# Starting the forget-attention half of the output projection earlier, with staged weight splits and bias splits moved around it

A Trainium2 kernel in raw Bass, reviewed for correctness before it was run.

## The reference

~~~python
import jax, jax.numpy as jnp
from jax import lax
import numpy as np
D_MODEL = 1024
BATCH = 1
SEQ = 512
DEPTH = 1
CHUNK = 64
N_FOX_HEADS = 8
N_SB_HEADS = 8
HEAD_DIM = D_MODEL // (N_FOX_HEADS + N_SB_HEADS)
FOX_WIDTH = N_FOX_HEADS * HEAD_DIM
SB_WIDTH = N_SB_HEADS * HEAD_DIM
MIX_WIDTH = FOX_WIDTH + SB_WIDTH
PROJ_DIM = 3 * FOX_WIDTH + N_FOX_HEADS + 3 * SB_WIDTH
Q_BLOCK = 128
N_EXPERTS = 32
TOP_K = 4
D_FF = D_MODEL
SWIGLU_LIMIT = 7.0
SWIGLU_ALPHA = 1.702
MOE_BLOCK = 128
RMS_EPS = 1e-5
kernel_name = "hymba_fox_stickbreaking_moe_block"
def _rmsnorm(x, g):
    xf = x.astype(jnp.float32)
    y = xf * lax.rsqrt(jnp.mean(xf * xf, axis=-1, keepdims=True) + RMS_EPS)
    return (y * g.astype(jnp.float32)).astype(x.dtype)
def _to_heads(t, n_heads):
    b, s, _ = t.shape
    return t.reshape(b, s, n_heads, HEAD_DIM).transpose(0, 2, 1, 3).astype(jnp.float32)
def _from_heads(t):
    b, h, s, d = t.shape
    return t.transpose(0, 2, 1, 3).reshape(b, s, h * d)
def _forgetting_attention(q, k, v, c):
    seq = q.shape[2]
    scale = HEAD_DIM ** -0.5
    outs = []
    for i in range(seq // Q_BLOCK):
        q0, q1 = i * Q_BLOCK, (i + 1) * Q_BLOCK
        s = jnp.einsum('bhqd,bhkd->bhqk', q[:, :, q0:q1], k[:, :, :q1]) * scale
        s = s + c[:, :, q0:q1, None] - c[:, :, None, :q1]
        causal = jnp.arange(q0, q1)[:, None] >= jnp.arange(q1)[None, :]
        p = jax.nn.softmax(jnp.where(causal, s, -jnp.inf), axis=-1)
        outs.append(jnp.einsum('bhqk,bhkd->bhqd', p, v[:, :, :q1]))
    return jnp.concatenate(outs, axis=2)
def _stick_breaking_attention(q, k, v):
    seq = q.shape[2]
    scale = HEAD_DIM ** -0.5
    outs = []
    for i in range(seq // Q_BLOCK):
        q0, q1 = i * Q_BLOCK, (i + 1) * Q_BLOCK
        z = jnp.einsum('bhqd,bhkd->bhqk', q[:, :, q0:q1], k[:, :, :q1]) * scale
        strict = jnp.arange(q0, q1)[:, None] > jnp.arange(q1)[None, :]
        log_1mb = jnp.where(strict, jax.nn.log_sigmoid(-z), 0.0)
        suffix = lax.cumsum(log_1mb, axis=3, reverse=True) - log_1mb
        log_a = jnp.where(strict, jax.nn.log_sigmoid(z) + suffix, -jnp.inf)
        outs.append(jnp.einsum('bhqk,bhkd->bhqd', jnp.exp(log_a), v[:, :, :q1]))
    return jnp.concatenate(outs, axis=2)
def _moe(h, w_router, b_router, w1, b1, w2, b2):
    b, s, d = h.shape
    n_tok = b * s
    t = h.reshape(n_tok, d)
    logits = (t @ w_router + b_router).astype(jnp.float32)
    top_v, top_i = lax.top_k(logits, TOP_K)
    top_w = jax.nn.softmax(top_v, axis=-1)
    n_asg = n_tok * TOP_K
    flat_e = top_i.reshape(n_asg).astype(jnp.int32)
    flat_tok = jnp.arange(n_asg, dtype=jnp.int32) // TOP_K
    flat_w = top_w.reshape(n_asg)
    order = jnp.argsort(flat_e)
    se, stok, sw = flat_e[order], flat_tok[order], flat_w[order]
    counts = jnp.zeros((N_EXPERTS,), jnp.int32).at[flat_e].add(1)
    start = jnp.cumsum(counts) - counts
    padded = (counts + MOE_BLOCK - 1) // MOE_BLOCK * MOE_BLOCK
    pend = jnp.cumsum(padded)
    pstart = pend - padded
    dest = pstart[se] + jnp.arange(n_asg, dtype=jnp.int32) - start[se]
    n_blocks = -(-n_asg // MOE_BLOCK) + N_EXPERTS
    n_rows = n_blocks * MOE_BLOCK
    tok_pad = jnp.full((n_rows,), n_tok, jnp.int32).at[dest].set(stok)
    w_pad = jnp.zeros((n_rows,), jnp.float32).at[dest].set(sw)
    block_e = jnp.minimum(
        jnp.searchsorted(pend, jnp.arange(n_blocks, dtype=jnp.int32) * MOE_BLOCK, side='right'),
        N_EXPERTS - 1).astype(jnp.int32)
    t_pad = jnp.concatenate([t, jnp.zeros((1, d), t.dtype)], axis=0)
    xb = t_pad[tok_pad].reshape(n_blocks, MOE_BLOCK, d)
    def expert_rows(args):
        xe, e = args
        hh = xe @ w1[e] + b1[e]
        glu = jnp.minimum(hh[:, :D_FF], SWIGLU_LIMIT)
        lin = jnp.clip(hh[:, D_FF:], -SWIGLU_LIMIT, SWIGLU_LIMIT)
        act = glu * jax.nn.sigmoid(SWIGLU_ALPHA * glu) * (lin + 1.0)
        return act @ w2[e] + b2[e]
    yb = lax.map(expert_rows, (xb, block_e)).reshape(n_rows, d)
    out = jnp.zeros((n_tok + 1, d), jnp.float32).at[tok_pad].add(
        yb.astype(jnp.float32) * w_pad[:, None])
    return out[:n_tok].reshape(b, s, d).astype(h.dtype)
def setup_inputs(seed: int = 0) -> dict:
    key = jax.random.key(seed)
    ks = jax.random.split(key, 16)
    nrm = jax.random.normal
    L = DEPTH
    x = nrm(ks[0], (BATCH, SEQ, D_MODEL), jnp.float32)
    norm1_g = 1.0 + 0.02 * nrm(ks[1], (L, D_MODEL), jnp.float32)
    w_in = nrm(ks[2], (L, D_MODEL, PROJ_DIM), jnp.float32) * D_MODEL ** -0.5
    b_f = jnp.linspace(1.0, 5.0, N_FOX_HEADS, dtype=jnp.float32)[None, :] + 0.1 * nrm(ks[3], (L, N_FOX_HEADS), jnp.float32)
    g_fox = 1.0 + 0.02 * nrm(ks[4], (L, FOX_WIDTH), jnp.float32)
    g_sb = 1.0 + 0.02 * nrm(ks[5], (L, SB_WIDTH), jnp.float32)
    w_out = nrm(ks[6], (L, MIX_WIDTH, D_MODEL), jnp.float32) * MIX_WIDTH ** -0.5
    norm2_g = 1.0 + 0.02 * nrm(ks[7], (L, D_MODEL), jnp.float32)
    w_router = nrm(ks[8], (L, D_MODEL, N_EXPERTS), jnp.float32) * D_MODEL ** -0.5
    b_router = 0.01 * nrm(ks[9], (L, N_EXPERTS), jnp.float32)
    w1 = nrm(ks[10], (L, N_EXPERTS, D_MODEL, 2 * D_FF), jnp.float32) * D_MODEL ** -0.5
    b1 = 0.01 * nrm(ks[11], (L, N_EXPERTS, 2 * D_FF), jnp.float32)
    w2 = nrm(ks[12], (L, N_EXPERTS, D_FF, D_MODEL), jnp.float32) * D_FF ** -0.5
    b2 = 0.01 * nrm(ks[13], (L, N_EXPERTS, D_MODEL), jnp.float32)
    norm_f_g = 1.0 + 0.02 * nrm(ks[14], (D_MODEL,), jnp.float32)
    return {"x": x, "norm1_g": norm1_g, "w_in": w_in, "b_f": b_f, "g_fox": g_fox,
            "g_sb": g_sb, "w_out": w_out, "norm2_g": norm2_g, "w_router": w_router,
            "b_router": b_router, "w1": w1, "b1": b1, "w2": w2, "b2": b2,
            "norm_f_g": norm_f_g}
def reference(x, norm1_g, w_in, b_f, g_fox, g_sb, w_out, norm2_g, w_router,
              b_router, w1, b1, w2, b2, norm_f_g):
    b, s, _ = x.shape
    splits = [FOX_WIDTH, 2 * FOX_WIDTH, 3 * FOX_WIDTH, 3 * FOX_WIDTH + N_FOX_HEADS,
              3 * FOX_WIDTH + N_FOX_HEADS + SB_WIDTH,
              3 * FOX_WIDTH + N_FOX_HEADS + 2 * SB_WIDTH]
    for l in range(DEPTH):
        h = _rmsnorm(x, norm1_g[l])
        proj = h @ w_in[l]
        fq, fk, fv, f_logit, sq, sk, sv = jnp.split(proj, splits, axis=-1)
        log_f = jax.nn.log_sigmoid(f_logit.astype(jnp.float32) + b_f[l].astype(jnp.float32))
        c = jnp.cumsum(log_f, axis=1).transpose(0, 2, 1)
        fox = _forgetting_attention(_to_heads(fq, N_FOX_HEADS), _to_heads(fk, N_FOX_HEADS),
                                    _to_heads(fv, N_FOX_HEADS), c)
        sb = _stick_breaking_attention(_to_heads(sq, N_SB_HEADS), _to_heads(sk, N_SB_HEADS),
                                       _to_heads(sv, N_SB_HEADS))
        mix = jnp.concatenate([_rmsnorm(_from_heads(fox), g_fox[l]),
                               _rmsnorm(_from_heads(sb), g_sb[l])], axis=-1).astype(x.dtype)
        x = x + mix @ w_out[l]
        x = x + _moe(_rmsnorm(x, norm2_g[l]), w_router[l], b_router[l],
                     w1[l], b1[l], w2[l], b2[l])
    return _rmsnorm(x, norm_f_g)
_drawn_inputs = setup_inputs
def setup_inputs(seed=0):
    import zlib
    import numpy as np
    out = dict(_drawn_inputs(seed))
    spreads = {}
    factors = {'b1': 8.0, 'b2': 8.0, 'norm_f_g': 2.876}
    for name, (base, spread) in spreads.items():
        noise = np.random.default_rng([zlib.crc32(name.encode()), seed]).standard_normal(out[name].shape)
        drawn = base * np.exp(spread * noise) if base else spread * noise
        out[name] = __import__('jax').numpy.asarray(drawn.astype(out[name].dtype))
    for name, factor in factors.items():
        out[name] = (out[name] * factor).astype(out[name].dtype)
    return out
~~~

## The kernel before

This version passed the check below.

Parts that the change does not touch are left out, as marked.

~~~python
import concourse.bass as bass
from concourse import mybir
from contextlib import ExitStack
F32 = mybir.dt.float32
F32R = mybir.dt.float32r
BF16 = mybir.dt.bfloat16
I32 = mybir.dt.int32
U32 = mybir.dt.uint32
ACT = mybir.ActivationFunctionType
ALU = mybir.AluOpType
AX = mybir.AxisListType
P = 128
D = 1024
KT = D // P
S = 512
TT = S // P
NH = 8
HD = 64
HW = NH * HD
E = 32
TOPK = 4
FF = D
EPS = 1e-5
LIMIT = 7.0
ALPHA = 1.702
MASKED = -1e30
BANK = 512
SLOT = 2048
SLOTS = 12
PIECE = 1024
STAGES = 4
UNITS = NH * TT
OVER = S * TOPK // P - 1
ITEMS = E + OVER
W_IN_PIECES = 2 * SLOTS
W_OUT_PIECES = KT
MOE0 = W_IN_PIECES + W_OUT_PIECES
OPROJ_PIECES = W_OUT_PIECES
W1P, W2P = 2 * KT, KT
EMPTY = 8192.0
WHOLE = 14
SPLIT = W1P + W2P - 2
# ... lines 43 to 49 left out
def build(nc, x, norm1_g, w_in, b_f, g_fox, g_sb, w_out, norm2_g, w_router, b_router, w1, b1, w2, b2,
# ... lines 51 to 55 left out
    with ExitStack() as ctx:
        def sb(name, shape, dt=F32):
            return ctx.enter_context(nc.sbuf_tensor(name, shape, dt))
        def sem(name):
            return ctx.enter_context(nc.semaphore(name))
        tn_d = nc.dram_tensor("tn_scratch", (S, D), F32, kind="Internal").ap()
        x2_d = nc.dram_tensor("x2_scratch", (S, D), F32, kind="Internal").ap()
        y_d = nc.dram_tensor("y_scratch", (S * TOPK, D), F32, kind="Internal").ap()
# ... lines 64 to 115 left out
        sel8 = slot(4)[0:NH, 0:NH * P].rearrange("p (h q) -> p h q", h=NH)
        negc = slot(4)[0:NH, 1024:1024 + S]
        csum = slot(4)[0:NH, 1536:1536 + S]
        fmax = slot(5)[0:NH, 1536:1536 + S]
        tri_raw, one_raw = slot(2)[:, 0:P], slot(2)[:, P:2 * P]
        sel8r = spr_hi[0:NH, 0:NH * P].rearrange("p (h q) -> p h q", h=NH)
        c_hi, c_lo = spr_lo[0:NH, 0:S], spr_lo[0:NH, S:2 * S]
        x2 = [ring[:, 10 * SLOT + t * D:10 * SLOT + (t + 1) * D] for t in range(TT)]
        tn = [qk2[:, i, :] for i in (0, 1, 4, 5)]
# ... lines 125 to 127 left out
        payload = qk[:, 8:11, :].rearrange("p a t -> p (a t)")[:, 0:16 * 2 * ITEMS].rearrange(
            "p (a c n) -> p a c n", a=16, c=2)
        b1raw = slot(7)[0:64, :]
        b2raw = slot(3)[0:64, 0:D]
        g2b = slot(6)[:, 0:D]
        small = slot(6)[:, D:2 * D]
# ... lines 134 to 140 left out
        bank = [ctx.enter_context(nc.psum_tensor(f"bank{i}", [P, BANK], F32)) for i in range(8)]
# ... lines 142 to 147 left out
        pmod = cols[0:64, 62:63]
        bfc = cols[0:NH, 63:64]
        ss3, rs3, r3 = cols[:, 64:68], cols[:, 68:72], cols[:, 72:76]
        row1 = cols[:, 76:92]
        epsc = cols[:, 92:93]
        smax = cols[:, 93:95]
        wfraw = sb("wfraw", [P, KT, NH])
        wfr = sb("wfr", [P, 2, KT * NH], F32R)
        wrt = small[:, 0:KT * E].rearrange("p (k e) -> p k e", k=KT)
        brb = small[:, 256:256 + E]
        wrg = small[:, 288:288 + KT * E].rearrange("p (k e) -> p k e", k=KT)
        chosen = small[:, 544:608].bitcast(BF16)
        g2col = cols[:, 96:104]
        full = [sem(f"slot{z}_full") for z in range(SLOTS)]
        x_in = [sem(f"x_in{t}") for t in range(TT)]
        g1_in, vec_in, wrt_in = sem("g1_in"), sem("vec_in"), sem("wrt_in")
        g2_in, bias_in, gf_in = sem("g2_in"), sem("bias_in"), sem("gf_in")
        consts = sem("consts")
        split_hi, split_lo = sem("split_hi"), sem("split_lo")
        used = sem("pieces_used")
        h_sq, h_rs, h_norm, h_turned, h_hi, h_lo = (sem(n) for n in ("h_sq", "h_rs", "h_norm", "h_turned", "h_hi", "h_lo"))
        qk_copied, v_copied = sem("qk_copied"), sem("v_copied")
        f_split, f_mm, f_steps, negc_ready = sem("f_split"), sem("f_mm"), sem("f_steps"), sem("negc_ready")
        s_ready, neg_ready, p_ready, ps_ready = sem("s_ready"), sem("neg_ready"), sem("p_ready"), sem("ps_ready")
        pt_turned, pt_ready, pvf_done = sem("pt_turned"), sem("pt_ready"), sem("pvf_done")
        z_ready, absz, ln_ready, sp_ready = sem("z_ready"), sem("absz"), sem("ln_ready"), sem("sp_ready")
        e_ready, sp_raw = sem("e_ready"), sem("sp_raw")
        loga_ready, a_ready, pvs_done = sem("loga_ready"), sem("a_ready"), sem("pvs_done")
        mix_hi, mix_sq, mix_lo = sem("mix_hi"), sem("mix_sq"), sem("mix_lo")
        o_copied, mixs_hi, mixs_lo, mixs_sq = (sem(n) for n in ("o_copied", "mixs_hi", "mixs_lo", "mixs_sq"))
        tri_ready = sem("tri_ready")
        ssm_done, rm_ready, oproj, x2_add = sem("ssm_done"), sem("rm_ready"), sem("oproj"), sem("x2_add")
        sq_summed = sem("sq_summed")
        rsm_ready, ms_read = sem("rsm_ready"), sem("ms_read")
        x2_in, x2_sq, x2_rs, tn_ready = sem("x2_in"), sem("x2_sq"), sem("x2_rs"), sem("tn_ready")
        r2_ready = sem("r2_ready")
        x2_out, tn_out = sem("x2_out"), sem("tn_out")
        tn_turned, tT_copied, logits_done, lgT_done, lgT_copied = (sem(n) for n in ("x2_turned", "tT_copied", "logits_done", "lgT_done", "lgT_copied"))
        wrg_ready = sem("wrg_ready")
        exp4, onehots, counted, slots_ready, tab_mm, tables = (sem(n) for n in ("exp4", "onehots", "counted", "slots_ready", "tab_mm", "tables"))
        bias_hi, bias_lo = sem("bias_hi"), sem("bias_lo")
        gath_zero = sem("gath_zero")
        idx_copied, gathered, x_turned, xT_hi_r, xT_lo_r = (sem(n) for n in ("idx_copied", "gathered", "x_turned", "xT_hi_ready", "xT_lo_ready"))
        sel1_r, sel2_r, sel1_used, clipped, sig_done, act_made = (sem(n) for n in ("sel1_ready", "sel2_ready", "bias1_added", "clipped", "sig_done", "act_made"))
        gs_made, weight_ready = sem("gs_made"), sem("weight_ready")
        a_turned, aT_hi_r, aT_lo_r, y_ready = (sem(n) for n in ("a_turned", "aT_hi_ready", "aT_lo_ready", "y_ready"))
        sidx_copied, scattered, all_scattered, yout_free = (sem(n) for n in ("sidx_copied", "scattered", "all_scattered", "yout_free"))
        fin_sum, fin_sq, fin_rs, fin_ready, out_done = (sem(n) for n in ("fin_sum", "fin_sq", "fin_rs", "fin_ready", "out_done"))
        fin_in = [[sem(f"fin_in{t}_{j}") for j in range(TOPK + 1)] for t in range(TT)]
        fin_again = sem("fin_again")
        steps = {n: sem(n + "_steps") for n in ("pool", "act", "dve")}
        count = {n: 0 for n in steps}
        def wait(eng, semaphore, value):
            if not (isinstance(value, int) and value == 0):
                eng.wait_ge(semaphore, value)
        def link(eng, name, ins):
            count[name] += 1
            ins.then_inc(steps[name], 1)
            eng.wait_ge(steps[name], count[name])
        def piece_ap(g):
            if g < W_IN_PIECES:
                return ring[:, g * PIECE:(g + 1) * PIECE]
            h = g - W_IN_PIECES
            return ring[:, 6 * SLOT + h * PIECE:6 * SLOT + (h + 1) * PIECE]
        def moe_slot(c):
# ... lines 213 to 215 left out
        class Run:
            def __init__(self, first, n, base):
                self.first, self.n, self.base = first, n, base
                self.turn0 = (base - MOE0) // (2 * SLOTS)
                self.used0 = base - OPROJ_PIECES
                self.split0 = MOE0 + first * SPLIT
            def split(self, r, j):
                return r * SPLIT + (self.split0 - W2P + before_piece(j + 1))
# ... lines 224 to 231 left out
        MAIN = Run(0, E, MOE0)
        REST = Run(E, OVER, MOE0 + E * (W1P + W2P))
        block = ctx.enter_context(nc.Block())
        @block.sync
        def _(sp):
# ... lines 237 to 240 left out
            for z in range(SLOTS):
                group, half = z // 2, z % 2
                c0 = (3 * HW + NH + group * HW) if group < 3 else (group - 3) * HW
                sp.dma_start(slot(z).rearrange("p (k n) -> p k n", k=4),
                             w_in_d.rearrange("(k p) n -> p k n", p=P)[:, 4 * half:4 * half + 4, c0:c0 + HW]
# ... lines 246 to 251 left out
            def load_w1(e, k, z):
                sp.dma_start(slot(z), w1_d[e, k]).then_inc(full[z], 16)
            sp.wait_ge(split_lo, W_IN_PIECES)
            for t in range(TT):
                sp.dma_start(x2[t], x_d[t * P:(t + 1) * P, :]).then_inc(x2_in, 16)
            sp.wait_ge(split_lo, W_IN_PIECES + 2)
            sp.dma_start(wrt, w_router_d.rearrange("(k p) e -> p k e", p=P)).then_inc(wrt_in, 16)
            sp.dma_start(brb, b_router[0:1, :].partition_broadcast(P)).then_inc(wrt_in, 16)
            sp.dma_start(g2b, norm2_g[0:1, :].partition_broadcast(P)).then_inc(g2_in, 16)
            sp.wait_ge(split_lo, W_IN_PIECES + 4)
            for h in range(2):
                sp.dma_start(b1raw[32 * h:32 * h + 32, :], b1[0]).then_inc(bias_in, 16)
            sp.wait_ge(mix_sq, NH)
            for h in range(2):
                sp.dma_start(b2raw[32 * h:32 * h + 32, :], b2[0]).then_inc(bias_in, 16)
            for c in range(3):
                load_w1(0, c, moe_slot(c))
            sp.wait_ge(bias_lo, 2)
            for c in (3, 7):
                load_w1(0, c, moe_slot(c))
# ... lines 272 to 357 left out
        def _(pool):
            pool.dma_start(wfraw[:], w_in_d.rearrange("(k p) n -> p k n", p=P)[:, :, 3 * HW:3 * HW + NH]).then_inc(vec_in, 16)
            pool.dma_start(bfc, b_f.rearrange("a h -> h a"), allow_slow_non_contiguous=True).then_inc(vec_in, 16)
            pool.dma_start(gmix[:, 0:4], g_fox[0].rearrange("(c p) -> p c", p=P), allow_slow_non_contiguous=True).then_inc(vec_in, 16)
# ... lines 362 to 445 left out
        def _(act):
            def hi(dst, src, wait_full, wait_used):
# ... lines 448 to 451 left out
                nc.scalar.copy(dst, src).then_inc(split_hi, 1)
            def hi_early(g):
                z = g // 2 if g < W_IN_PIECES else 6 + (g - W_IN_PIECES) // 2
                hi(stage_hi[:, g % STAGES, :], piece_ap(g),
# ... lines 456 to 502 left out
            def mix_evac(n):
# ... lines 504 to 506 left out
                nc.scalar.activation(hT_hi[half, c, :], bank[3][half, :], ACT.Copy, scale=gmix[half, c:c + 1]).then_inc(mix_hi, 1)
                nc.scalar.activation(qk[half, c, :], bank[3][half, :], ACT.Square).then_inc(mix_sq, 1)
            for u in range(UNITS + 3):
                if u < UNITS:
                    n = (u % TT + 1) * P
                    act.wait_ge(z_ready, u + 1)
# ... lines 513 to 523 left out
                if u == fill_at(63):
                    qk_evac(4)
                if 2 <= u < UNITS + 2:
                    sb_exp(u - 2)
                if u >= 6 and (u - 6) % TT == 0:
                    copy_o((u - 6) // TT)
                for g in range(16, W_IN_PIECES):
                    if split_at(g) == u:
                        hi_early(g)
            def stick_mix(c):
                if c == 0:
                    act.wait_ge(o_copied, NH)
                    act.wait_ge(used, W_IN_PIECES)
                nc.scalar.activation(hT_hi[:, 4 + c, :], qk[:, 8 + c, :], ACT.Copy, scale=gmix[:, 4 + c:5 + c]).then_inc(mixs_hi, 1)
                nc.scalar.activation(qk[:, 12 + c, :], qk[:, 8 + c, :], ACT.Square).then_inc(mixs_sq, 1)
            def scale_of_norm(kind):
                cs = slice(4 * kind, 4 * kind + 4)
                act.wait_ge(ssm_done, 2 - kind)
                nc.scalar.activation(rsm[:, cs], bank[7][:, cs], ACT.Ln, scale=1.0 / HW, bias=epsc).then_inc(ms_read, 1)
                act.wait_ge(ms_read, 2 - kind)
                nc.scalar.activation(rm[:, cs], rsm[:, cs], ACT.Exp, scale=-0.5).then_inc(rsm_ready, 1)
            for u in range(UNITS + 4):
                if u < UNITS:
                    n = (u % TT + 1) * P
                    act.wait_ge(neg_ready, u + 1)
                    if u >= 4:
                        act.wait_ge(pt_turned, u - 3)
                    nc.scalar.activation(pbuf[:, u % 4, 0:n], sbank[u % 4][:, 0:n], ACT.Exp,
                                         bias=negmax[:, u % 2:u % 2 + 1],
                                         accum_out=rsum[:, u % 2:u % 2 + 1]).then_inc(p_ready, 1)
                if u < 4:
                    stick_mix(u)
                    hi_early(W_IN_PIECES + u)
                if u == 7:
                    scale_of_norm(1)
                if u >= 7 and (u - 7) % TT == 0:
                    mix_evac((u - 7) // TT)
            act.wait_ge(oproj, 8)
            for g in range(W_IN_PIECES + 4, MOE0):
                hi_early(g)
            scale_of_norm(0)
            act.wait_ge(bias_in, 64)
            nc.scalar.copy(bias1, b1raw).then_inc(bias_hi, 1)
            nc.scalar.copy(bias2, b2raw).then_inc(bias_hi, 1)
            nc.scalar.preload_act_table_set("sqrt_and_others")
            for t in range(TT):
                for h in range(2):
                    act.wait_ge(tn_turned, 2 * t + h + 1)
                    nc.scalar.copy(tT[h][:, :, t * P:(t + 1) * P], bank[2 * t + h][:].rearrange("p (k t) -> p k t", k=4)).then_inc(tT_copied, 1)
                act.wait_ge(x2_add, 2 * TT + 2 * t + 2)
                nc.scalar.activation(tn[t], x2[t], ACT.Square, accum_out=ss2[:, t:t + 1]).then_inc(x2_sq, 1)
                act.wait_ge(x2_sq, t + 1)
                nc.scalar.activation(rs2[:, t:t + 1], ss2[:, t:t + 1], ACT.Sqrt, scale=1.0 / D, bias=epsc).then_inc(x2_rs, 1)
                act.wait_ge(lgT_done, t + 1)
                nc.scalar.copy(lgT[:, t * P:(t + 1) * P], bank[0][0:E, t * P:(t + 1) * P]).then_inc(lgT_copied, 1)
            nc.scalar.preload_act_table_set("natural_log_exp_and_others")
            act.wait_ge(exp4, 1)
            nc.scalar.activation(rt[:, 0:16], rt[:, 0:16], ACT.Exp).then_inc(exp4, 1)
            nc.scalar.preload_act_table_set("sigmoid_and_others")
            def hi_moe(j, z, turns, used_at):
                h = j % 2
                hi(stage_hi[:, j % STAGES, :], slot(z)[:, h * PIECE:(h + 1) * PIECE],
                   (full[z], turns) if h == 0 else None, used_at)
            def x_evac(t):
                act.wait_ge(x_turned, t + 1)
                nc.scalar.copy(xT_hi[:, 0:4, :], bank[6][:].rearrange("p (k t) -> p k t", k=4)).then_inc(xT_hi_r, 1)
                nc.scalar.copy(xT_7, bank[7][:, 3 * P:4 * P])
# ... lines 591 to 607 left out
            def run_items(run):
# ... lines 609 to 612 left out
                for j in range(W1P):
# ... lines 614 to 617 left out
                    z = moe_slot(j // 2)
                    if b == MOE0 and j < STAGES:
                        hi_moe(j, z, turns(z, T0 + 1), None)
                    else:
# ... lines 622 to 664 left out
        def _(dve):
# ... lines 666 to 670 left out
            def lo(dst, src, hi_ap, g1):
                dve.wait_ge(split_hi, g1)
                nc.vector.tensor_tensor(dst, src, hi_ap.bitcast(F32), ALU.subtract).then_inc(split_lo, 1)
            def lo_early(g):
                lo(stage_lo[:, g % STAGES, :], piece_ap(g), stage_hi[:, g % STAGES, :], g + 1)
            dve.wait_ge(g1_in, 16)
# ... lines 677 to 681 left out
            for j in range(2 * TT):
# ... lines 683 to 685 left out
                nc.vector.tensor_tensor(hT_lo[a], bank[4 + j % 4][:].rearrange("p (k t) -> p k t", k=4),
                                        hT_hi[a].bitcast(F32), ALU.subtract).then_inc(h_lo, 1)
                if j == 3:
                    for g in range(STAGES):
# ... lines 690 to 704 left out
            nc.vector.tensor_tensor(wfr[:, 1, :], wfraw[:].rearrange("p k h -> p (k h)"), wfr[:, 0, :].bitcast(F32),
                                    ALU.subtract).then_inc(f_split, 1)
            v_evac(2)
            lo_early(15)
            fu, m = csum, fmax
            def forget_gate(part):
                if part == 0:
                    dve.wait_ge(f_mm, 1)
                    dve.wait_ge(consts, 15)
                    nc.vector.tensor_scalar(fu, bank[3][0:NH, :], bfc, None, ALU.add).then_inc(f_steps, 1)
                    dve.wait_ge(f_steps, 1)
                    nc.vector.scalar_tensor_tensor(out=negc, in0=fu, scalar=-1.0, in1=fu, op0=ALU.mult, op1=ALU.min).then_inc(f_steps, 1)
# ... lines 717 to 723 left out
            for u in range(UNITS + 3):
                if 1 <= u <= UNITS:
# ... lines 726 to 738 left out
                    nc.vector.tensor_tensor(spr_lo[:, sp_cols(v)], spraw[:, v % 2, 0:n], spr_hi[:, sp_cols(v)].bitcast(F32),
                                            ALU.subtract).then_inc(sp_ready, 1)
                if u in (1, 6):
                    forget_gate(u // 6)
                for g in range(16, W_IN_PIECES):
                    if split_at(g) == u:
                        lo_early(g)
            dve.wait_ge(loga_ready, UNITS)
            chained(nc.vector.tensor_copy(c_hi, fu))
            nc.vector.tensor_tensor(c_lo, fu, c_hi.bitcast(F32), ALU.subtract).then_inc(negc_ready, 1)
            nc.vector.tensor_copy(sel8r, sel8).then_inc(negc_ready, 1)
            def stick_mix_lo(c):
                dve.wait_ge(mixs_hi, c + 1)
                nc.vector.scalar_tensor_tensor(out=hT_lo[:, 4 + c, :], in0=qk[:, 8 + c, :], scalar=gmix[:, 4 + c:5 + c],
                                               in1=hT_hi[:, 4 + c, :].bitcast(F32), op0=ALU.mult, op1=ALU.subtract).then_inc(mixs_lo, 1)
            def add_squares(kind, c, ready):
                dve.wait_ge(*ready)
# ... lines 756 to 758 left out
                else:
                    ins.then_inc(sq_summed, 1)
            def mix_lo_part(n):
                half = slice(64 * (n % 2), 64 * (n % 2) + 64)
                c = n // 2
                dve.wait_ge(mix_sq, n + 1)
                nc.vector.scalar_tensor_tensor(out=hT_lo[half, c, :], in0=bank[3][half, :], scalar=gmix[half, c:c + 1],
                                               in1=hT_hi[half, c, :].bitcast(F32), op0=ALU.mult, op1=ALU.subtract).then_inc(mix_lo, 1)
            def add_oproj(half, j, b):
                t, h = j // 2, j % 2
                dve.wait_ge(oproj, 8 * half + j + 1)
                if half:
                    dve.wait_ge(x2_add, j + 1)
                dst = x2[t][:, h * BANK:(h + 1) * BANK]
                o = 0 if half else 4
                nc.vector.scalar_tensor_tensor(out=dst, in0=b[:], scalar=rm[:, o + t:o + t + 1], in1=dst,
                                               op0=ALU.mult, op1=ALU.add).then_inc(x2_add, 1)
            for u in range(UNITS + 4):
                if 3 <= u < UNITS + 3:
                    v = u - 3
                    n = (v % TT + 1) * P
# ... lines 780 to 782 left out
                    nc.vector.tensor_copy(ptbuf[:, v % 2, 0:n], sbank[v % 4][:, 0:n]).then_inc(pt_ready, 1)
                if 1 <= u <= UNITS:
                    v = u - 1
                    n = (v % TT + 1) * P
                    dve.wait_ge(p_ready, v + 1)
                    chained(nc.vector.reciprocal(rinv[:, v % 2:v % 2 + 1], rsum[:, v % 2:v % 2 + 1]))
                    nc.vector.tensor_scalar(pbuf[:, v % 4, 0:n], pbuf[:, v % 4, 0:n], rinv[:, v % 2:v % 2 + 1], None,
                                            ALU.mult).then_inc(ps_ready, 1)
                if u < UNITS:
                    n = (u % TT + 1) * P
                    dve.wait_ge(s_ready, u + 1)
                    if u >= 2:
                        dve.wait_ge(neg_ready, u - 1)
                    chained(nc.vector.tensor_reduce(smax[:, u % 2:u % 2 + 1], sbank[u % 4][:, 0:n], AX.X, ALU.max))
                    if u >= 2:
                        dve.wait_ge(p_ready, u - 1)
                    nc.vector.tensor_scalar(negmax[:, u % 2:u % 2 + 1], smax[:, u % 2:u % 2 + 1], -1.0, None, ALU.mult).then_inc(neg_ready, 1)
                if u == 0:
                    v_evac(5)
                if 1 <= u < 5:
                    stick_mix_lo(u - 1)
                    if u >= 2:
                        add_squares(1, u - 1, (mixs_sq, u))
                    lo_early(W_IN_PIECES + u - 1)
                if u == 7:
                    dve.wait_ge(rsm_ready, 1)
                    dve.wait_ge(x2_in, 16 * TT)
                if u >= 9 and (u - 9) % 4 == 0:
                    add_oproj(0, (u - 9) // 4, bank[5 + (u - 9) // 4 % 3])
                if u >= 8 and (u - 8) % TT == 0:
                    n = (u - 8) // TT
                    mix_lo_part(n)
                    if n % 2 and n > 1:
                        add_squares(0, n // 2, (mix_sq, n + 1))
            add_squares(0, 3, (mix_sq, NH))
            mix_lo_part(NH - 1)
            add_oproj(0, 7, bank[5 + 7 % 3])
            for g in range(W_IN_PIECES + 4, MOE0):
                lo_early(g)
            dve.wait_ge(bias_hi, 2)
            nc.vector.tensor_tensor(bias1[32:64, :], b1raw[32:64, :], bias1[32:64, :].bitcast(F32), ALU.subtract).then_inc(bias_lo, 1)
            nc.vector.tensor_tensor(bias2[32:64, :], b2raw[32:64, :], bias2[32:64, :].bitcast(F32), ALU.subtract).then_inc(bias_lo, 1)
            dve.wait_ge(rsm_ready, 2)
            def normalise(t):
                dve.wait_ge(x2_rs, t + 1)
                nc.vector.reciprocal(r2[:, t:t + 1], rs2[:, t:t + 1]).then_inc(r2_ready, 1)
                dve.wait_ge(r2_ready, t + 1)
                nc.vector.scalar_tensor_tensor(out=tn[t], in0=x2[t], scalar=r2[:, t:t + 1], in1=g2b,
                                               op0=ALU.mult, op1=ALU.mult).then_inc(tn_ready, 1)
            for j in range(4):
                add_oproj(1, j, bank[j])
            dve.wait_ge(wrt_in, 32)
            nc.vector.tensor_tensor(wrg, wrt, g2col.unsqueeze(2).to_broadcast([P, KT, E]), ALU.mult).then_inc(wrg_ready, 1)
            dve.wait_ge(g2_in, 16)
            for j in range(4, 8):
                add_oproj(1, j, bank[j])
                if j % 2:
                    normalise(j // 2 - 2)
            normalise(2)
            normalise(3)
            def part(o, n):
                return rt[:, o:o + n]
            w4 = part(0, 16)
            v8 = part(16, 32)
            i8 = part(48, 32).bitcast(U32)
            kf = part(80, 16)
            lg = part(96, 128)
            oh = part(224, 512).rearrange("p (a e) -> p a e", e=E)
            pos = part(864, 128)
            cnt = part(992, 32)
            nov = part(1024, 32)
            incl = part(1056, 32)
            oba = part(1088, 32)
            jj = part(1120, 128)
            g1 = part(1248, 128)
            Bv = part(1376, 32)
            item = part(1408, 128)
            slt = part(1536, 128)
            sumw = part(1664, 4)
# ... lines 862 to 877 left out
            w44 = w4.rearrange("p (t k) -> p t k", k=TOPK)
            nc.vector.tensor_tensor(w44, v84[:, :, 0:4], v84[:, :, 0:1].to_broadcast([P, TT, TOPK]), ALU.subtract).then_inc(exp4, 1)
            dve.wait_ge(steps["dve"], count["dve"])
            chained(nc.vector.tensor_copy(kf.rearrange("p (t k) -> p t k", k=TOPK),
                                          i8.rearrange("p (t k) -> p t k", k=8)[:, :, 0:4]))
            iota_e = iotas[:, 0:E]
            chained(nc.vector.tensor_tensor(oh, iota_e.unsqueeze(1).to_broadcast([P, 16, E]),
                                            kf.unsqueeze(2).to_broadcast([P, 16, E]), ALU.is_equal))
            with nc.allow_low_precision(reason="the sum of at most one 1 and zeros is exact"):
                nc.vector.tensor_reduce(chosen.rearrange("p (t e) -> p t e", e=E),
                                        oh.rearrange("p (t k) e -> p t e k", k=TOPK), AX.X, ALU.add).then_inc(onehots, 1)
# ... lines 889 to 894 left out
            chained(nc.vector.tensor_tensor_scan(incl, nov, ones[:, 0:E], 0.0, ALU.add, ALU.mult))
            chained(nc.vector.tensor_tensor(oba, incl, nov, ALU.subtract))
            chained(nc.vector.tensor_scalar(g1, pos, float(P), None, ALU.is_ge))
            chained(nc.vector.scalar_tensor_tensor(out=jj, in0=pos, scalar=2.0 * P, in1=g1, op0=ALU.is_ge, op1=ALU.add))
# ... lines 899 to 947 left out
            def turned_lo(dst_lo, dst_hi, ready, done, t, tiles):
                for h in range(2):
                    n = min(tiles - 4 * h, 4)
                    dve.wait_ge(ready, t * 2 + (h + 1))
                    nc.vector.tensor_tensor(dst_lo[:, 4 * h:4 * h + n, :], bank[6 + h][:, 0:n * P].rearrange("p (k t) -> p k t", k=n),
                                            dst_hi[:, 4 * h:4 * h + n, :].bitcast(F32), ALU.subtract).then_inc(done, 1)
            def at_col(tab, i, rows=P):
                return tab[0:rows, i:i + 1] if isinstance(i, int) else tab[0:rows, bass.ds(i, 1)]
# ... lines 956 to 1056 left out
        def _(pe):
# ... lines 1058 to 1142 left out
            def pv_fox(u):
# ... lines 1144 to 1146 left out
                if i == 0 and n >= 2:
                    pe.wait_ge(mix_lo, n - 1)
                for kb in range(i + 1):
                    mm = pe.matmul(bank[3][half, i * P:(i + 1) * P], vbuf[:, kb, n * HD:(n + 1) * HD],
                                   ptbuf[:, u % 2, kb * P:(kb + 1) * P], start=kb == 0, stop=kb == i)
                mm.then_inc(pvf_done, 1)
            def pv_stick(u):
# ... lines 1154 to 1156 left out
                pe.wait_ge(a_ready, u + 1)
                if i == 0 and n >= 2:
                    pe.wait_ge(o_copied, n - 1)
                if u == 0:
# ... lines 1161 to 1164 left out
            pe.wait_ge(consts, 15)
            fill = [(g, kk, c) for g in range(12, W_IN_PIECES) for kk in range(2) for c in range(4)]
            for u in range(UNITS + 3):
                if u < UNITS:
                    z_scores(u)
                if u < FILL0:
                    forget_logits(4 * u)
                for part in range(3):
                    if part == 1 and 2 <= u < UNITS + 2:
                        log_a(u - 2)
                    if part == 2 and u >= 3:
                        pv_stick(u - 3)
                    if FILL0 <= u < FILL0 + UNITS:
                        project(*fill[3 * (u - FILL0) + part])
            def sums(kind):
                pe.wait_ge(sq_summed, 2 - kind)
                for t in range(TT):
                    mm = pe.matmul(bank[7][:, 4 * kind + t:4 * kind + t + 1], qk[:, 12 * kind, t * P:(t + 1) * P],
                                   ones[:, 0:1], start=True, stop=True)
                mm.then_inc(ssm_done, 1)
            def out_project(half, i, j, b):
                t, h = j // 2, j % 2
                c = 4 - 4 * half + i
                ts = slice(t * P, (t + 1) * P)
                hs = slice(h * BANK, (h + 1) * BANK)
                return three(b[:], hT_hi[:, c, ts], hT_lo[:, c, ts], stage_hi[:, i, hs], stage_lo[:, i, hs], i == 0, i == 3)
            pe.wait_ge(negc_ready, 2)
            pe.wait_ge(qk_copied, 16)
            for u in range(UNITS + 4):
                if 3 <= u < UNITS + 3:
                    turn_p(u - 3)
                if u >= 4:
                    if u == 4:
                        pe.wait_ge(v_copied, 2 * TT)
                        pe.wait_ge(o_copied, NH)
                    if u < 8:
                        pe.wait_ge(mixs_lo, u - 3)
                        pe.wait_ge(split_lo, W_IN_PIECES + u - 3)
                    if u == 6:
                        sums(1)
                    pv_fox(u - 4)
                    j, i = (u - 4) // 4, (u - 4) % 4
                    if i == 0 and j == 2:
                        pe.wait_ge(ms_read, 1)
                    if i == 0 and j >= 3:
                        pe.wait_ge(x2_add, j - 2)
                    mm = out_project(0, i, j, bank[5 + j % 3])
                    if i == 3:
                        mm.then_inc(oproj, 1)
                if u < UNITS:
                    scores(u)
            pe.wait_ge(mix_sq, NH)
            pe.wait_ge(mix_lo, NH)
            pe.wait_ge(x2_add, 8)
            sums(0)
            def fox_block(j, pieces=range(4)):
                for i in pieces:
                    pe.wait_ge(split_lo, W_IN_PIECES + 4 + i + 1)
                    mm = out_project(1, i, j, bank[j])
                    if i == 3:
                        mm.then_inc(oproj, 1)
            def turn_x2(j):
                pe.wait_ge(x2_add, 2 * TT + j + 1)
                t, h = j // 2, j % 2
                for k in range(4):
                    mm = pe.transpose(bank[j][:, k * P:(k + 1) * P], x2[t][:, (4 * h + k) * P:(4 * h + k + 1) * P], identF[:])
                mm.then_inc(tn_turned, 1)
            def logits(t):
                pe.wait_ge(tT_copied, 2 * t + 2)
                if t == 0:
                    pe.wait_ge(wrg_ready, 1)
                else:
                    pe.wait_ge(lgT_copied, t)
                for k in range(KT):
                    mm = pe.matmul(bank[0][0:E, t * P:(t + 1) * P], wrg[:, k, :], tT[k // 4][:, k % 4, t * P:(t + 1) * P],
                                   start=k == 0, stop=k == KT - 1)
                mm.then_inc(lgT_done, 1)
            for i in range(4):
                for j in range(4):
                    fox_block(j, (i,))
            fox_block(4)
            turn_x2(0)
            fox_block(5)
            turn_x2(1)
            fox_block(6)
            logits(0)
            turn_x2(2)
            turn_x2(3)
            pe.wait_ge(ms_read, 2)
            fox_block(7)
            logits(1)
            turn_x2(4)
            turn_x2(5)
            logits(2)
            turn_x2(6)
            turn_x2(7)
            logits(3)
            pe.wait_ge(lgT_copied, TT)
            for t in range(TT):
                mm = pe.transpose(bank[1][:, t * E:(t + 1) * E], lgT[:, t * P:(t + 1) * P], identF[0:E, 0:E])
            mm.then_inc(logits_done, 1)
            pe.wait_ge(onehots, 1)
            for t in range(TT):
                for v in range(t + 1):
                    pe.matmul(bank[5][:, t * E:(t + 1) * E], (before if v == t else onesB)[:], chosen[:, v * E:(v + 1) * E],
                              start=v == 0, stop=v == t)
            for v in range(TT):
                mm = pe.matmul(bank[5][:, 128:160], onesB[:], chosen[:, v * E:(v + 1) * E], start=v == 0, stop=v == TT - 1)
# ... lines 1273 to 1289 left out
            def bias_1(t):
                pe.wait_ge(sel1_r, t + 1)
                wait(pe, clipped, t * 2)
                for c in range(4):
                    mm = pe.matmul(bank[c][:], sel1, bias1[:, c * BANK:(c + 1) * BANK], start=True, stop=False)
                mm.then_inc(sel1_used, 1)
            def bias_2(t):
                pe.wait_ge(sel2_r, t + 1)
                wait(pe, y_ready, t)
                for c in range(2):
                    pe.matmul(bank[4 + c][:], sel2, bias2[:, c * BANK:(c + 1) * BANK], start=True, stop=False)
            def multiply(j, at, T_hi, T_lo, k, b0, stop):
                pe.wait_ge(split_lo, at)
                for (w, m) in ((T_hi, stage_hi), (T_hi, stage_lo), (T_lo, stage_hi)):
                    for h in range(2):
                        mm = pe.matmul(bank[b0 + h][:], w[:, k, :], m[:, j % STAGES, h * BANK:(h + 1) * BANK],
                                       start=False, stop=stop and w is T_lo)
                mm.then_inc(used, 1)
            def multiply_whole(j, z, turns):
# ... lines 1309 to 1314 left out
            def run_items(run):
# ... lines 1316 to 1349 left out
                for j in range(W2P):
                    multiply(j, run.split(n, j), aT_hi, aT_lo, j, 4, j == KT - 1)
            pe.wait_ge(bias_lo, 2)
            run_items(MAIN)
            pe.wait_ge(tables, 1)
# ... lines 1355 to 1357 left out
_INS = ["x", "norm1_g", "w_in", "b_f", "g_fox", "g_sb", "w_out", "norm2_g", "w_router", "b_router",
        "w1", "b1", "w2", "b2", "norm_f_g"]
def kernel(**inputs):
# ... lines 1361 to 1365 left out
    for name in _INS:
        a = np.ascontiguousarray(inputs[name])
        arrays[f"in_{name}"] = a
        args.append(nc.dram_tensor(f"in_{name}", a.shape, mybir.dt.from_np(a.dtype), kind="ExternalInput").ap())
    out = nc.dram_tensor("out", (1, S, D), F32, kind="ExternalOutput").ap()
# ... lines 1371 to 1374 left out
~~~

## The change

The second half of the output projection used to begin only after the first half had fully ended. Its four weight pieces were split into high and low parts after the attention loop, and the norm sums were taken before any of its matmuls. The change refills each of the first three stage buffers as soon as its last reader has finished, using a new semaphore `stage_left`. TensorE then runs nine of the partial products before it needs the last head pair. The bias split on VectorE moves behind the first three residual adds, off the critical path.

~~~diff
--- before.py
+++ after.py
@@ -176,9 +176,9 @@
         mix_hi, mix_sq, mix_lo = sem("mix_hi"), sem("mix_sq"), sem("mix_lo")
         o_copied, mixs_hi, mixs_lo, mixs_sq = (sem(n) for n in ("o_copied", "mixs_hi", "mixs_lo", "mixs_sq"))
         tri_ready = sem("tri_ready")
         ssm_done, rm_ready, oproj, x2_add = sem("ssm_done"), sem("rm_ready"), sem("oproj"), sem("x2_add")
-        sq_summed = sem("sq_summed")
+        sq_summed, stage_left = sem("sq_summed"), sem("stage_left")
         rsm_ready, ms_read = sem("rsm_ready"), sem("ms_read")
         x2_in, x2_sq, x2_rs, tn_ready = sem("x2_in"), sem("x2_sq"), sem("x2_rs"), sem("tn_ready")
         r2_ready = sem("r2_ready")
         x2_out, tn_out = sem("x2_out"), sem("tn_out")
@@ -557,11 +557,13 @@
                 if u == 7:
                     scale_of_norm(1)
                 if u >= 7 and (u - 7) % TT == 0:
                     mix_evac((u - 7) // TT)
+                if u > UNITS:
+                    act.wait_ge(stage_left, u - UNITS)
+                    hi_early(W_IN_PIECES + 4 + u - UNITS - 1)
             act.wait_ge(oproj, 8)
-            for g in range(W_IN_PIECES + 4, MOE0):
-                hi_early(g)
+            hi_early(MOE0 - 1)
             scale_of_norm(0)
             act.wait_ge(bias_in, 64)
             nc.scalar.copy(bias1, b1raw).then_inc(bias_hi, 1)
             nc.scalar.copy(bias2, b2raw).then_inc(bias_hi, 1)
@@ -813,25 +815,27 @@
                     n = (u - 8) // TT
                     mix_lo_part(n)
                     if n % 2 and n > 1:
                         add_squares(0, n // 2, (mix_sq, n + 1))
+                if u > UNITS:
+                    lo_early(W_IN_PIECES + 4 + u - UNITS - 1)
             add_squares(0, 3, (mix_sq, NH))
             mix_lo_part(NH - 1)
             add_oproj(0, 7, bank[5 + 7 % 3])
-            for g in range(W_IN_PIECES + 4, MOE0):
-                lo_early(g)
-            dve.wait_ge(bias_hi, 2)
-            nc.vector.tensor_tensor(bias1[32:64, :], b1raw[32:64, :], bias1[32:64, :].bitcast(F32), ALU.subtract).then_inc(bias_lo, 1)
-            nc.vector.tensor_tensor(bias2[32:64, :], b2raw[32:64, :], bias2[32:64, :].bitcast(F32), ALU.subtract).then_inc(bias_lo, 1)
+            lo_early(MOE0 - 1)
             dve.wait_ge(rsm_ready, 2)
             def normalise(t):
                 dve.wait_ge(x2_rs, t + 1)
                 nc.vector.reciprocal(r2[:, t:t + 1], rs2[:, t:t + 1]).then_inc(r2_ready, 1)
                 dve.wait_ge(r2_ready, t + 1)
                 nc.vector.scalar_tensor_tensor(out=tn[t], in0=x2[t], scalar=r2[:, t:t + 1], in1=g2b,
                                                op0=ALU.mult, op1=ALU.mult).then_inc(tn_ready, 1)
-            for j in range(4):
+            for j in range(3):
                 add_oproj(1, j, bank[j])
+            dve.wait_ge(bias_hi, 2)
+            nc.vector.tensor_tensor(bias1[32:64, :], b1raw[32:64, :], bias1[32:64, :].bitcast(F32), ALU.subtract).then_inc(bias_lo, 1)
+            nc.vector.tensor_tensor(bias2[32:64, :], b2raw[32:64, :], bias2[32:64, :].bitcast(F32), ALU.subtract).then_inc(bias_lo, 1)
+            add_oproj(1, 3, bank[3])
             dve.wait_ge(wrt_in, 32)
             nc.vector.tensor_tensor(wrg, wrt, g2col.unsqueeze(2).to_broadcast([P, KT, E]), ALU.mult).then_inc(wrg_ready, 1)
             dve.wait_ge(g2_in, 16)
             for j in range(4, 8):
@@ -1208,16 +1212,14 @@
                         pe.wait_ge(ms_read, 1)
                     if i == 0 and j >= 3:
                         pe.wait_ge(x2_add, j - 2)
                     mm = out_project(0, i, j, bank[5 + j % 3])
+                    if j == 7 and i < 3:
+                        mm.then_inc(stage_left, 1)
                     if i == 3:
                         mm.then_inc(oproj, 1)
                 if u < UNITS:
                     scores(u)
-            pe.wait_ge(mix_sq, NH)
-            pe.wait_ge(mix_lo, NH)
-            pe.wait_ge(x2_add, 8)
-            sums(0)
             def fox_block(j, pieces=range(4)):
                 for i in pieces:
                     pe.wait_ge(split_lo, W_IN_PIECES + 4 + i + 1)
                     mm = out_project(1, i, j, bank[j])
@@ -1238,11 +1240,18 @@
                 for k in range(KT):
                     mm = pe.matmul(bank[0][0:E, t * P:(t + 1) * P], wrg[:, k, :], tT[k // 4][:, k % 4, t * P:(t + 1) * P],
                                    start=k == 0, stop=k == KT - 1)
                 mm.then_inc(lgT_done, 1)
-            for i in range(4):
-                for j in range(4):
+            pe.wait_ge(mix_lo, 6)
+            for i in range(3):
+                for j in range(3):
                     fox_block(j, (i,))
+            pe.wait_ge(x2_add, 8)
+            sums(0)
+            pe.wait_ge(mix_lo, NH)
+            for j in range(3):
+                fox_block(j, (3,))
+            fox_block(3)
             fox_block(4)
             turn_x2(0)
             fox_block(5)
             turn_x2(1)
~~~

## The check

The check is the build for the chip, then a run in the instruction-level simulator with its race detector on. The run must end, and the outputs must be finite and agree with the reference within bounds. The ways it can end:

A. it passes
B. a data race: two accesses to the same memory (SBUF, PSUM or DRAM) that nothing orders, a PSUM bank conflict among them
C. a semaphore race: a wait that different increments can meet, or an increment or clear that is not ordered with a wait and can change what the wait sees
D. deadlock or hang: instructions wait on each other for ever, whether the build finds the cycle, the simulator stops, or the run times out
E. NaN or inf turns up in an output or on the way
F. wrong values: finite, but they differ from the reference by more than the check allows
G. a read of memory that was never written or still holds another tile's data, or an access out of bounds
H. the build refuses the kernel: no space, an operand or instruction that the hardware rules do not allow, or a check of the builder such as low-precision accumulation
I. the chip stops the program with an error

## The review, before the run

Highest risk is the early refill of the stage buffers. Stage `i` was last read by `out_project(0, i, 7, ...)`. With `j == 7` that falls at PE trips u = 32, 33 and 34 for i = 0, 1, 2, and each of these adds one to `stage_left`. ScalarE waits for 1, 2, 3 at u = 33, 34, 35 and splits pieces 28, 29, 30, which map to stages 0, 1, 2. Piece 31 (stage 3) still waits for `oproj` 8, whose increment is on the last reader of stage 3. VectorE's `lo_early` waits `split_hi` 29, 30, 31, 32, so its writes of `stage_lo` follow the same PE reads transitively. Pieces stay in order on both engines, so `split_hi` and `split_lo` counts still name the right piece.

Deadlock:
- PE u = 32 needs `pt_ready` 29 (VectorE u = 31), `mix_lo` 6 (u = 28) and `x2_add` 5 (u = 25).
- PE u = 33 and 34 need `pt_ready` 30 and 31, which come from copies at the top of VectorE trips 32 and 33, ahead of the `lo_early` of trip 33.
- The copy in VectorE trip 34 needs `turn_p(31)` in PE trip 34, which needs only `ps_ready` 32 from VectorE trip 32.
- ScalarE has issued every exp by u = 31. Its `mix_evac(7)` at u = 35 needs `pv_fox(31)`, which needs the copy of VectorE trip 34. No cycle appears.

Banks of the early blocks: `for j in range(3)` opens groups in banks 0, 1, 2. If the score banks include these, their last readers are the `ptbuf` copies, and `pv_fox(28..31)` consumes those copies in PE's own earlier trips, so they are free. Bank 3 is still read by `mix_evac(7)` and `mix_lo_part(7)`. It is first overwritten by `fox_block(3)`, after `pe.wait_ge(mix_lo, NH)`. `mix_lo_part` waits `mix_sq`, so dropping the explicit `mix_sq` wait loses nothing.

`sums(0)` writes bank 7. `pe.wait_ge(x2_add, 8)` stands before it, so the earlier projection data there has been read. It also waits `sq_summed` 2, which follows `add_squares(0, 3, (mix_sq, NH))`. Three accumulation groups stay open in banks 0 to 2 meanwhile. Its start flags touch only bank 7, so no partial sum is lost. `fox_block(7)` still waits `ms_read` 2.

Operands: blocks i = 0..2 read `hT_hi/lo[:, i]`, heads 0 to 5, covered by `mix_lo` 6. Heads 6 and 7 write only c = 3, which is read after `mix_lo` 8.

`oproj` order: the i = 3 pieces finish j = 0, 1, 2, then `fox_block(3)`. Increments 9 to 12 keep the order `add_oproj(1, j)` expects.

Tail: `lo_early(31)` precedes the `rsm_ready` wait on VectorE. ScalarE does `hi_early(31)`, then waits `ssm_done` 2 from `sums(0)`, which needs `x2_add` 8 and `sq_summed` 2, both given by VectorE before its `rsm_ready` wait. No cycle.

Moved bias split: it still waits `bias_hi` 2. ScalarE produces that after `bias_in` 64, from four DMAs of 16. The sync queue reloads slots 3 and 7 only after `bias_lo` 2, and PE waits `bias_lo` 2 before the experts. Nothing before the split needs the later loads. `turn_x2(0)` and `tT_copied` can now precede the split. A temporary sharing `b1raw` or `b2raw` would then race, but those slots become expert weights right after `bias_lo`, which makes such sharing implausible.

Numerics: every bank still accumulates i = 0, 1, 2, 3 with start at 0 and stop at 3, so sums are unchanged. The added semaphore keeps the total near 142, under the 256 on the core, of which some are reserved.

The place that deserves least trust is the moved bias split, because the placement of `tT`, `bias1` and `bias2` is in omitted lines. Second is the exact map of score banks.

Chances: A 90%, B 4%, C 1%, D 2%, E 0.5%, F 1%, G 0.5%, H 0.5%, I 0.5%.
Forecast: A

## The result

The version passed the check.

## Which parts matter

Each of these was run through the same check:

- the change without its part at lines 817 to 824 (from `add_squares(0, 3, (mix_sq, NH))`) of the kernel before: failed with a data race ("RaceCondition: Single-core race (core 0) / READ(act_hi) without proper synchronization with prior op WRITE(act_hi) which is DVE instruction #349, but this READ is only synchronized with DVE instructions through #348. / Prior Instruction I-3086 : DVE TensorTensor wait:S[bias_hi]>=2 out=[dt.float32r@act_hi_set+133120:[[4096, 32], [1, 2048]]] in=[dt.float32@ring_set+800768:[[24576, 32], [1, 2048]], dt.float32@act_hi_set+133120:[[4096, 32], [1, 2048]]] op=AluOpType.subtract  update:S[bias_lo]++1")
- the change without its part at lines 1216 to 1245 (from `pe.wait_ge(mix_sq, NH)`) of the kernel before: passed the check

## Why

The run passed, so every access in the finished version was ordered as far as the race detector sees. These lines carry the riskiest places.

**Refilled stage buffers.** In `out_project(0, i, j, ...)`, `j = (u - 4) // 4` is 7 at PE trips u = 32, 33, 34 for i = 0, 1, 2. These trips are the last readers of stages 0, 1 and 2, and `mm.then_inc(stage_left, 1)` sits on their last matmul. ScalarE waits for 1, 2, 3 at its trips 33, 34, 35 and calls `hi_early` for pieces 28, 29, 30, whose `g % STAGES` is 0, 1, 2. Piece 31 keeps `act.wait_ge(oproj, 8)`, the mark of stage 3's last reader. VectorE follows through `split_hi`. At the first two of these waits, one count lower would let ScalarE write a stage under a matmul that reads it (not run). At the third, `mix_evac(7)` stands before `hi_early(30)` and needs the result of `pv_fox(31)`, which PE issues after that reader; its own wait is in omitted lines.

**Bank 3.** The early loops stop at `range(3)`, because bank 3 still holds head 7 for `mix_evac(7)` and `mix_lo_part(7)`. The first new write there is `fox_block(3)`, after `pe.wait_ge(mix_lo, NH)`. With `j` up to 3 in the early loops, PE would overwrite that head with nothing to order it (not run).

**Operand column 3.** Heads 6 and 7 write `hT_hi` and `hT_lo` at c = 3. Of the second half's pieces, only i = 0..2 run before `mix_lo` reaches 8, and `mix_lo` 6 covers heads 0 to 5.

**The moved bias split.** It works in place: `bias1[32:64, :]` is both output and second input, so it must run exactly once. The run without the part at lines 817 to 824 restores the old split while the new one, after `add_oproj(1, 2, ...)`, stays. The race names a DVE TensorTensor that waits for `bias_hi` 2, writes 32 partitions by 2048 columns and adds to `bias_lo`. That width is `bias1`, since `bias2` has 1024 columns. The source offset 800768 is 32 × 24576 + 7 × 2048, which is `slot(7)` from partition 32: `b1raw`.

The message does not name the reader. The second `bias1` split fits best. In the restored text `lo_early(31)` stands directly before the first `bias1` split. `fox_block(j, (3,))` waits `split_lo` 32, which `lo_early(31)` gives. VectorE then waits on `oproj` 9 to 11 before the second split. That chain reaches the instruction before the first split and no further, which matches #349 against #348. It holds if the part also takes out the in-loop `lo_early`, as its start at line 817 suggests. With that line kept, `split_lo` would count pieces 28 to 30 twice.

This run therefore points to the old copy as the part that has to go. It does not test the early low-part splits alone. Even with an order added, the second subtraction would leave about the high part where the low part belongs, a value fault (not run).

**PE order.** The run without the part at lines 1216 to 1245 passed. The old order, with `sums(0)` first and all blocks after `mix_lo` 8, is also correct beside the early stage refill and the moved split. The reorder is not needed for right results.

**Not settled.** No run leaves out `stage_left` or the ScalarE part. No time is shown, so the gain is unknown. The placement of `tT` and the map of score banks stand in omitted lines; only the pass speaks for them.

## On a chip

No chip run is shown. In the printed code the new overlaps rest on semaphores carried by the producing instructions, not on timing, so that order should hold on a chip. The Trainium skill's page "PSUM — Partial Sum Buffer" says two engines on one bank and quadrant at the same time raise an error on silicon; whether the simulator covers every such pair, and whether the reorder saves time, nothing shown settles.

## The review in hindsight

The forecast was right. The deciding step was the count of `stage_left`: trips 32, 33, 34 set against ScalarE's waits of 1, 2, 3 and stages 0, 1, 2, with piece 31 left on `oproj` 8. The bank 3 argument, that its first overwrite follows `pe.wait_ge(mix_lo, NH)`, closed the next risk by a line of code.

The review put its least trust in the moved bias split, and the one failing run does land there. The cause in that run is not the one the review weighed. The review considered a temporary that shares `b1raw` or `b2raw`. The run points to the split itself being executed twice in place.

Some weaknesses remain. The sharing question was closed with "makes such sharing implausible", which is a judgement and not a line. The review also never noted that `bias1[32:64, :]` is input and output of the same instruction, which is visible in the diff and is why the old copy had to go when the new one came.

## What to carry to other kernels

When an in-place operation is moved, check that the old copy is gone and that it still runs exactly once: the run that kept both copies failed with a data race. Program order on one engine does not make the second copy safe; the Trainium skill's page "VectorE: DVE Perf Modes" reports stale same-engine reads without a semaphore. When a buffer is refilled earlier, find its last reader on each engine that reads it by trip number, check that the refill waits, directly or through a chain of semaphores, for all of them to complete, and check the wait value for each buffer. Test each half of a reorder by itself: here the matmul reorder proved to be optional for correctness.
